# A change to a kernel

A Trainium2 kernel in raw Bass. Each change is traced through the code before it is run; then its result is given, and at the end why.

## The inputs

From the reference program:

~~~python
D_MODEL = 1024
BATCH = 1
SEQ = 2048
DEPTH = 1
DEC_BATCH = 8
DEC_SEQ = 16
PAST_LEN = 256
CHUNK = 64
LEFT_CHUNKS = 8
LEFT_CONTEXT = LEFT_CHUNKS * CHUNK
MIX_WIDTH = D_MODEL
HEAD_DIM = 64
ATT_WIDTH = MIX_WIDTH // 2
RWKV_WIDTH = MIX_WIDTH - ATT_WIDTH
ATT_HEADS = ATT_WIDTH // HEAD_DIM
RWKV_HEADS = RWKV_WIDTH // HEAD_DIM
MAX_REL_DIST = 128
DECAY_LORA = 64
ICLR_LORA = 64
RMS_EPS = 1e-6
GN_EPS = 64e-5
ATT_COLS = 4 * ATT_WIDTH
RWKV_SHIFT_COLS = 3 * RWKV_WIDTH + DECAY_LORA + ICLR_LORA
IN_COLS = ATT_COLS + RWKV_SHIFT_COLS + RWKV_WIDTH
kernel_name = 'hymba_chunkattn_rwkv7_stream_step'
F32 = jnp.float32
_drawn_inputs = setup_inputs
def setup_inputs(seed: int = 0) -> dict:
    key = jax.random.key(seed)
    ks = jax.random.split(key, 24)
    n = lambda i, shape: jax.random.normal(ks[i], shape, F32)
    win = min(LEFT_CONTEXT, PAST_LEN)
    return {
        'x_prompt': n(0, (BATCH, SEQ, D_MODEL)),
        'x_sample': n(1, (DEC_BATCH, DEC_SEQ, D_MODEL)),
        'cache_attn_k': n(2, (DEPTH, DEC_BATCH, ATT_HEADS, win, HEAD_DIM)),
        'cache_attn_v': n(3, (DEPTH, DEC_BATCH, ATT_HEADS, win, HEAD_DIM)),
        'state_rwkv_wkv': 0.1 * n(4, (DEPTH, DEC_BATCH, RWKV_HEADS, HEAD_DIM, HEAD_DIM)),
        'state_rwkv_shift': n(5, (DEPTH, DEC_BATCH, 1, RWKV_SHIFT_COLS)),
        'norm_gain': 1.0 + 0.05 * n(6, (DEPTH, D_MODEL)),
        'w_in': n(7, (DEPTH, D_MODEL, IN_COLS)) * D_MODEL ** -0.5,
        'q_norm_gain': 1.0 + 0.05 * n(8, (DEPTH, HEAD_DIM)),
        'k_norm_gain': 1.0 + 0.05 * n(9, (DEPTH, HEAD_DIM)),
        'rel_pos_bias': 0.1 * n(10, (DEPTH, ATT_HEADS, 2 * MAX_REL_DIST + 1)),
        'shift_mix': jax.random.uniform(ks[11], (DEPTH, RWKV_SHIFT_COLS), F32),
        'decay_base': jax.random.uniform(ks[12], (DEPTH, RWKV_WIDTH), F32, -6.0, -1.0),
        'decay_lora_up': 0.1 * n(13, (DEPTH, DECAY_LORA, RWKV_WIDTH)),
        'iclr_base': 0.1 * n(14, (DEPTH, RWKV_WIDTH)),
        'iclr_lora_up': n(15, (DEPTH, ICLR_LORA, RWKV_WIDTH)) * ICLR_LORA ** -0.5,
        'key_remove_scale': 0.85 + 0.05 * n(16, (DEPTH, RWKV_WIDTH)),
        'key_iclr_scale': 1.0 + 0.05 * n(17, (DEPTH, RWKV_WIDTH)),
        'bonus_scale': 0.1 * n(18, (DEPTH, RWKV_HEADS, HEAD_DIM)),
        'out_norm_gain': 1.0 + 0.05 * n(19, (DEPTH, RWKV_WIDTH)),
        'out_norm_bias': 0.01 * n(20, (DEPTH, RWKV_WIDTH)),
        'w_out': n(21, (DEPTH, MIX_WIDTH, D_MODEL)) * MIX_WIDTH ** -0.5,
    }
def setup_inputs(seed=0):
    import zlib
    import numpy as np
    out = dict(_drawn_inputs(seed))
    spreads = {}
    factors = {'q_norm_gain': 8.0, 'rel_pos_bias': 8.0, 'out_norm_gain': 3.085, 'out_norm_bias': 23.124}
    for name, (base, spread) in spreads.items():
        noise = np.random.default_rng([zlib.crc32(name.encode()), seed]).standard_normal(out[name].shape)
        drawn = base * np.exp(spread * noise) if base else spread * noise
        out[name] = __import__('jax').numpy.asarray(drawn.astype(out[name].dtype))
    for name, factor in factors.items():
        out[name] = (out[name] * factor).astype(out[name].dtype)
    return out
~~~

## The kernel

This version passes the check below. Parts that the changes do not touch are left out, as marked.

~~~python
import math
from contextlib import ExitStack
import concourse.bass as bass
from concourse import mybir
F32 = mybir.dt.float32
F32R = mybir.dt.float32r
ACT = mybir.ActivationFunctionType
ALU = mybir.AluOpType
AX_X = mybir.AxisListType.X
P = 128
D = 1024
KT = D // P
HD = 64
H = 8
PAIRS = H // 2
AW = H * HD
TILES = 16
DEC = TILES
NS, SL = 8, 16
# ... lines 20 to 25 left out
CH = 64
# ... lines 27 to 31 left out
def wait(eng, sem, value):
    if isinstance(value, int) and value <= 0:
        return
    eng.wait_ge(sem, value)
# ... lines 36 to 49 left out
SHARED_W = 37376
AT_X, AT_W, AT_XT, AT_RAW, AT_TEMP = 0, 16384, 24576, 28672, 30720
AT_XS0, AT_CONSTS = AT_XT, AT_XT + SHIFT_COLS
AT_XS1, AT_PARAMS, AT_GATE_X = AT_W, AT_W + 2 * D, AT_W + 4 * D
AT_SPARE = AT_W + 4 * D - AW - P
SHIFT_W0, GT = 4, 4
SIZES = (4, 4, 3, 3, 3)
XS_BLOCKS, V_BLOCKS = (0, 1, 2, 3, 4, 5, 6, 7, 12), (8, 9, 10, 11)
XS_TILES = len(XS_BLOCKS)
# ... lines 59 to 62 left out
        at = 5 if g == 0 else 0
# ... lines 64 to 71 left out
class Shared:
    def __init__(self, nc, ctx):
        self.nc = nc
        self.base = (nc.sbuf_base + 31) // 32 * 32
        ctx.enter_context(nc.sbuf_tensor("slab", [P, SHARED_W], F32))
        def sem(name):
            return ctx.enter_context(nc.semaphore("n_" + name))
# ... lines 79 to 88 left out
        self.silu_ready, self.z_ready = sem("silu_ready"), sem("z_ready")
# ... lines 90 to 109 left out
def attention_phase(nc, io, shared):
    with ExitStack() as ctx:
        def sb(name, shape, dt=F32):
            return ctx.enter_context(nc.sbuf_tensor("a_" + name, shape, dt))
        held = []
        def sem(name):
            held.append(ctx.enter_context(nc.semaphore("a_" + name)))
            return held[-1]
        def bank(name, n=1):
            return ctx.enter_context(nc.psum_tensor("a_ps_" + name, [P, n * 512], F32))
# ... lines 120 to 123 left out
        def at(name, shape, word, dt=F32):
            return shared.place("a_" + name, shape, word, dt)
# ... lines 126 to 140 left out
        rstd, row = sb("rstd", [P, DEC + 1]), sb("row", [P, P])
# ... lines 142 to 147 left out
        small = sb("small", [P, 80])
# ... lines 149 to 153 left out
        ps_proj, ps_s, ps_p, ps_turn, ps_out = bank("proj"), bank("s", 3), bank("p", 2), bank("turn"), bank("out")
# ... lines 155 to 541 left out
        def _(pe):
# ... lines 543 to 576 left out
            def scores(t, c):
# ... lines 578 to 585 left out
                def product(e, a, b, out):
                    half, r = slice(e * HD, (e + 1) * HD), ring(t, a)
# ... lines 588 to 669 left out
WIDTHS = (4, 8, 16, 32, 64)
# ... lines 671 to 680 left out
    for mode, size in (("p", CH), ("s", SL)):
        same = s // size == t // size
# ... lines 683 to 698 left out
def rwkv_projection_phase(nc, io, shared):
    with ExitStack() as ctx:
        def sb(name, shape, dt=F32):
            return ctx.enter_context(nc.sbuf_tensor("j_" + name, shape, dt))
        held = []
        def sem(name):
            held.append(ctx.enter_context(nc.semaphore("j_" + name)))
            return held[-1]
        def at(name, shape, word, dt=F32):
            return shared.place("j_" + name, shape, word, dt)
# ... lines 709 to 730 left out
        ps = [ctx.enter_context(nc.psum_tensor(f"j_ps{i}", [P, GT * P], F32)) for i in range(2)]
# ... lines 732 to 1028 left out
    at = [next(r, None) for r in runs]
    while any(a is not None for a in at):
        i = min((a, i) for i, a in enumerate(at) if a is not None)[1]
        at[i] = next(runs[i], None)
def rwkv_phase(nc, io, shared):
    with ExitStack() as ctx:
        def sb(name, shape, dt=F32):
            return ctx.enter_context(nc.sbuf_tensor("r_" + name, shape, dt))
        held = []
        def sem(name):
            held.append(ctx.enter_context(nc.semaphore("r_" + name)))
            return held[-1]
# ... lines 1041 to 1045 left out
        PW = PAIRS * P
# ... lines 1047 to 1049 left out
        NCH = P // CH
        UNITS = NCH * PAIRS
        NB = NS // NCH
        def at(name, shape, word, dt=F32):
            return shared.place("r_" + name, shape, word, dt)
# ... lines 1055 to 1058 left out
        TEMPS = ("sig", "acc", "inv_g", "a_gate", "kk", "kk_n", "fac", "kmod", "bmul", "rk", "bt", "kt", "w_mat")
        sig, acc, inv_g, a_gate, kk, kk_n, fac, kmod, bmul, rk, bt, kt, w_temp = (at(n, [P, PW], AT_TEMP + i * PW) for i, n in enumerate(TEMPS))
# ... lines 1061 to 1064 left out
        late = sb("late", [P, 4 * NCH * PAIRS * 2 * CH])
        LATE = NCH * PAIRS * 2 * CH
# ... lines 1067 to 1069 left out
        ar = [sb("ar", [P, PAIRS, NCH, 2, CH])[:], second(0).rearrange("p (c n k l) -> p c n k l", c=PAIRS, n=NCH, k=2)]
        g_last = sb2("g_last", [P, PAIRS, NS])
        v_tok, v_swap, k_swap, b_tok = (sb2(n, [P, UNITS, HD]) for n in ("v_tok", "v_swap", "k_swap", "b_tok"))
        km, bm = ([sb(n, [P, UNITS, 2, CH])[:], second(i).rearrange("p (m k l) -> p m k l", m=UNITS, k=2)]
                  for i, n in ((1, "km"), (2, "bm")))
        bonus = sb2("bonus", [P, UNITS])
# ... lines 1076 to 1081 stand in the diff
        (w_hi, w_lo), (x_hi, x_lo), x_raw = shared.gate_w, shared.gate_x, shared.raw
        (out_hi, out_lo), z_gate, z_att, z = shared.out_w, shared.z_gate, shared.z_att, shared.z
        out_raw = x_raw + [at(f"out_raw{i}", [P, KT, P], AT_TEMP + (4 + i) * D) for i in range(2)]
        z_hi = [x_hi, at("z_hi1", [P, KT, P], AT_XS1, F32R)]
        z_lo = [x_lo, at("z_lo1", [P, KT, P], AT_XS1 + D, F32R)]
# ... lines 1087 to 1093 stand in the diff
        ar_of = late[:, 0:OF_AR].rearrange("p (c m b l) -> p c m b l", c=PAIRS, m=2, b=NB)
        v_of, u_of = (late[:, OF_AR + i * OF_TOK:OF_AR + (i + 1) * OF_TOK].rearrange("p (c b d) -> p c b d", c=PAIRS, b=NB)
                      for i in range(2))
# ... lines 1097 to 1108 stand in the diff
        lora_w = param("lora")
        gn = param("out_norm").rearrange("p (j c d) -> p j c d", j=2, c=PAIRS)
        def spread(ap, n):
            return ap.rearrange("p (k o) -> p k o", o=1).broadcast_to([P, ap.shape[1], n])
# ... lines 1113 to 1116 left out
        def heads(ap):
            return ap.rearrange("p (h d) -> p h d", h=H)
        def pair_cols(c):
            return slice(c * P, (c + 1) * P)
        def half(i):
            return slice(i * HD, (i + 1) * HD)
        def unit(n, c):
            return n * PAIRS + c
        def cols(n, c):
            return slice(unit(n, c) * HD, (unit(n, c) + 1) * HD)
        def chunk(n):
            return slice(n * CH, (n + 1) * CH)
        def units_of(n):
            return slice(n * PAIRS, (n + 1) * PAIRS)
        def cols_of(n):
            return slice(n * PAIRS * HD, (n + 1) * PAIRS * HD)
# ... lines 1133 to 1135 left out
        gate_stored, w_hi_ready, w_lo_ready, x_hi_ready, x_lo_ready = sems2("gate_stored"), shared.gate_w_hi, shared.gate_w_lo, shared.gate_x_hi, shared.gate_x_lo
        set_up, head_sums_ready = sem("set_up"), sem("head_sums_ready")
        JOBS = ("decay", "iclr", "kk_sum", "k_tok", "b_tok", "B0", "B1", "K0", "K1", "bonus")
# ... lines 1139 to 1148 stand in the diff
        z_opened, z_gated, z_turned, z_hi_ready, z_lo_ready = sem("z_opened"), sem("z_gated"), sem("z_turned"), sem("z_hi_ready"), sem("z_lo_ready")
        y_summed, y_added = sem("y_summed"), sem("y_added")
# ... lines 1151 to 1154 left out
        JOB_ORDER = ((("bonus", -1), ("decay", 0), ("k_tok", -1), ("B0", -1), ("B1", -1)),
                     (("iclr", 0), ("b_tok", -1), ("K0", -1), ("K1", -1), ("kk_sum", 0)))
        LEVELS = {"p": len(WIDTHS), "s": len(WIDTHS) - 2}
        LP = LEVELS["p"]
        LEVEL_AT, CHAIN_AT = 4.1, (20.5, 26.85)
# ... lines 1160 to 1186 left out
        def was_read(eng, t, name):
            eng.wait_ge(job_read[name], t + 1)
        def need(eng, t, *names):
            for n in names:
                eng.wait_ge(ready[n], t + 1)
# ... lines 1192 to 1216 left out
        def tiles(eng, front, back, mix=nothing, tail=nothing, gates=nothing, first_gates=nothing, out=nothing):
# ... lines 1218 to 1242 left out
        def v_arrived(eng, t, u):
            eng.wait_ge(v_loaded[u], 48 * (t // 2 + 1))
# ... lines 1245 to 1370 left out
        def _(pool):
# ... lines 1372 to 1392 left out
                nc.gpsimd.tensor_tensor(c4(kmod[:]), xs[u][:, 4:8], c4(fac[:]), ALU.mult).then_inc(ready["kmod"], 1)
# ... lines 1394 to 1399 left out
                nc.gpsimd.tensor_tensor(rk[:], rk[:], kmod[:], ALU.mult).then_inc(ready["rkr"], 1)
# ... lines 1401 to 1403 left out
                nc.gpsimd.tensor_tensor(bmul[:], kk_n[:], a_gate[:], ALU.mult).then_inc(ready["bmul"], 1)
# ... lines 1405 to 1427 left out
                            nc.gpsimd.tensor_tensor(halves, halves, base, ALU.add).then_inc(ready["y_based"], 1)
# ... lines 1429 to 1431 left out
            def tail(t, u, mode):
# ... lines 1433 to 1442 left out
                nc.gpsimd.tensor_tensor(heads(y_tok[:]), heads(y_tok[:]), spread(y_rstd, HD), ALU.mult).then_inc(ready["y_scaled"], 1)
# ... lines 1444 to 1448 left out
                nc.gpsimd.tensor_tensor(halves, halves, gain, ALU.mult).then_inc(ready["y_gained"], 1)
                yield 12.5
                need(pool, t, "y_gained")
                nc.gpsimd.tensor_tensor(halves, halves, base, ALU.add).then_inc(ready["y_based"], 1)
                yield 14.1
                need(pool, t, "y_based", "v_bonus")
                nc.gpsimd.tensor_tensor(y_tok[:], y_tok[:], y_sq[:], ALU.add).then_inc(ready["out"], 1)
            def split_x(t):
                for i in range(2):
                    ks = slice(4 * i, 4 * i + 4)
                    pool.wait_ge(x_hi_ready, 2 * t + i + 1)
                    nc.gpsimd.tensor_tensor(x_lo[:, ks, :], x_raw[t % 2][:, ks, :], x_hi[:, ks, :].bitcast(F32), ALU.subtract).then_inc(x_lo_ready, 1)
# ... lines 1461 to 1464 left out
            def out(t, u, mode):
                yield 0.9
                for k in range(2):
                    pool.wait_ge(shared.out_w_hi, k + 1)
                    nc.gpsimd.tensor_tensor(out_lo[:, k, :], out_raw[k][:].rearrange("p k n -> p (k n)"), out_hi[:, k, :].bitcast(F32),
                                            ALU.subtract).then_inc(shared.out_w_lo, 1)
            tiles(pool, front, back, mix, tail, gates, out=out)
        @block.scalar
        def _(act):
            act.wait_ge(set_up, 5)
            def mix(t, u, mode):
# ... lines 1476 to 1482 left out
                ps, read = written(act, t, "decay")
# ... lines 1484 to 1488 left out
                ps, read = written(act, t, "iclr")
# ... lines 1490 to 1497 left out
            def front(t, u, mode):
# ... lines 1499 to 1514 left out
                wait(act, ready["ps_y"], t - 1)
# ... lines 1516 to 1519 left out
                for name, buf in (("k_tok", k_swap), ("b_tok", b_tok)):
                    if name == "k_tok":
                        yield 14
                        ps, read = written(act, t, "bonus")
                        nc.scalar.activation(bonus[u][:], ps[:, 0:2 * UNITS].rearrange("p (m o) -> p m o", o=2)[:, :, 0], ACT.Copy).then_inc(read, 1)
# ... lines 1525 to 1536 stand in the diff
                    nc.scalar.activation(rhs[:, units_of(n)].rearrange("p m d -> p (m d)"), ps_rhs[:, cols_of(n)], ACT.Copy).then_inc(rhs_ready, 1)
# ... lines 1538 to 1544 stand in the diff
                past(act, t, "out")
                nc.scalar.activation(y_sq[:], y_tok[:], ACT.Square).then_inc(ready["y_sq"], 1)
                yield 8.3
                need(act, t, "y_var")
                nc.scalar.activation(y_rstd, y_var, ACT.Ln, scale=1.0 / HD, bias=gn_eps).then_inc(ready["y_log"], 1)
                need(act, t, "y_log")
                nc.scalar.activation(y_rstd, y_rstd, ACT.Exp, scale=-0.5).then_inc(ready["y_rstd"], 1)
            def split_x(t):
                act.wait_ge(gate_x_loaded[t % 2], 16 * (t // 2 + 1))
                wait(act, gate_written, 2 * t)
                for i in range(2):
                    ks = slice(4 * i, 4 * i + 4)
                    nc.scalar.activation(x_hi[:, ks, :], x_raw[t % 2][:, ks, :], ACT.Copy).then_inc(x_hi_ready, 1)
            def copy_gates(t, j):
# ... lines 1559 to 1562 left out
                nc.scalar.activation(gate_out[j][:], ps_gate[:], ACT.Copy).then_inc(gate_copied, 1)
# ... lines 1564 to 1570 left out
            def first_gates(t, u, mode):
                for i in range(4, 8 if t == 0 else 4):
# ... lines 1573 to 1575 left out
                    nc.scalar.activation(w_hi[:, j, ks, :], gate_block(x_raw[i % 2][:]), ACT.Copy).then_inc(w_hi_ready, 1)
# ... lines 1577 to 1585 left out
            def out(t, u, mode):
                def split_w(k):
# ... lines 1588 to 1590 left out
                    nc.scalar.activation(out_hi[:, k, :], out_raw[k % 4][:].rearrange("p k n -> p (k n)"), ACT.Copy).then_inc(shared.out_w_hi, 1)
                def round_z(n, i):
                    act.wait_ge(z_turned, 2 * n + i + 1)
                    nc.scalar.activation(z_hi[n][:, 4 * i:4 * i + 4, :].rearrange("p k n -> p (k n)"), ps_job[i][:], ACT.Copy).then_inc(z_hi_ready, 1)
# ... lines 1595 to 1626 left out
        def _(dve):
# ... lines 1628 to 1630 left out
            def mix(t, u, mode):
# ... lines 1632 to 1641 left out
                last.then_inc(ready["fac"], 1)
# ... lines 1643 to 1645 left out
                nc.vector.tensor_tensor(kk_lo[:], kk_sq[:], kk_hi[:].bitcast(F32), ALU.subtract).then_inc(ready["kk_lo"], 1)
                yield 32.45
                ps, read = written(dve, t, "kk_sum")
                past(dve, t, "ahat", "bmul")
                nc.vector.tensor_scalar(kk_n[:], ps[:], 1e-24, None, ALU.max).then_inc(read, 1)
# ... lines 1651 to 1660 left out
            def front(t, u, mode):
# ... lines 1662 to 1670 left out
                wait(dve, ready["ps_y"], t - 1)
                scaled(u, 0, c4(kk_n[:]), True, mode).then_inc(ready["ahat"], 1)
                yield 10.4
                r_arrived(dve, t, u)
                scaled(u, 1, xs[u][:, 0:4], False, mode).then_inc(ready["rhat"], 1)
# ... lines 1676 to 1678 left out
                nc.vector.scalar_tensor_tensor(out=bt[:], in0=bmul[:], scalar=-1.0, in1=inv_g[:], op0=ALU.mult,
                                               op1=ALU.mult).then_inc(ready["bt"], 1)
# ... lines 1681 to 1683 left out
                nc.vector.tensor_tensor(kt[:], kmod[:], inv_g[:], ALU.mult).then_inc(ready["kt"], 1)
# ... lines 1685 to 1687 left out
                nc.vector.tensor_copy(g_last[u][:, :, 0:k], runs(g_run, mode)[:, :, :, CH if mode == "p" else SL]).then_inc(ready["g_last"], 1)
                wait(dve, ready["ps_y"], t - 1)
                for name, out, n in (("B0", bm, 0), ("K0", km, 0), ("B1", bm, 1), ("K1", km, 1)):
                    yield GRAM_AT[n] + 1.2
                    ps, read = written(dve, t, name)
                    nc.vector.tensor_tensor(out[u][:, units_of(n)].rearrange("p c k l -> p c (k l)"), c4(ps[:]),
                                            repeated(const("gram", mode), PAIRS), ALU.mult).then_inc(read, 1)
                    if name == "K1":
                        yield 31.2
                        need(dve, t, "a_eye")
                        wait(dve, u_written, 2 * (t - 1))
                        nc.vector.tensor_tensor(z_mat[u][:], bm[u][:, :, 0, :], repeated(const("pairs"), UNITS), ALU.mult).then_inc(ready["z2"], 1)
                        yield 31.4
                        need(dve, t, "z2")
                        nc.vector.transpose(y_mat[u][:].rearrange("p m n -> p (m n)"), z_mat[u][:].rearrange("p m n -> p (m n)")).then_inc(ready["y2"], 1)
            def back(t, u, mode):
                L = LEVELS[mode]
                for l in range(L):
# ... lines 1706 to 1720 stand in the diff
                        dve.wait_ge(s_written, 2 * t + n + 1)
                        need(dve, t, "g_last")
                        nc.vector.tensor_tensor(state[:], state[:], ps_s[:, cols_of(n)].rearrange("p (c d) -> p c d", c=PAIRS),
                                                ALU.add).then_inc(s_added, 1)
                        dve.wait_ge(s_added, 2 * t + n + 1)
                        nc.vector.tensor_tensor(state[:], state[:], g_last[u][:, :, n:n + 1].broadcast_to([P, PAIRS, HD]),
                                                ALU.mult).then_inc(state_ready, 1)
                else:
                    yield LEVEL_AT * 3
                    need(dve, t, "ahat", "rhat")
                    need(dve, t - 1, "ps_y")
                    stream_cols = const("stream_cols").rearrange("p (o b l) -> p o b l", o=1, b=NB).broadcast_to([P, 2, NB, CH])
                    for n in range(NCH):
# ... lines 1734 to 1736 left out
                        for c in range(PAIRS):
                            src = ar[u][:, c, n].rearrange("p k (o l) -> p k o l", o=1).broadcast_to([P, 2, NB, CH])
                            nc.vector.tensor_tensor(ar_of[:, c], src, stream_cols, ALU.mult).then_inc(ar_masked, 1)
                if mode == "s":
                    need(dve, t, "g_last")
                    dve.wait_ge(states_loaded, 16)
                    for n in range(NCH):
# ... lines 1744 to 1752 stand in the diff
                        nc.vector.tensor_tensor(states[:, :, now, :], states[:, :, now, :], g_l, ALU.mult).then_inc(dec_state, 1)
            def tail(t, u, mode):
                yield 2
                need(dve, t, "ps_y")
# ... lines 1757 to 1766 stand in the diff
                    need(dve, t, "y_centred")
                    dve.wait_ge(u_written, 2 * (DEC + 1))
                    gain = gn[:, 0].rearrange("p (o c) d -> p o (c d)", o=1).broadcast_to([P, NCH, PAIRS * HD])
                    nc.vector.tensor_tensor(halves[0], halves[1], gain, ALU.mult).then_inc(ready["y_gained"], 1)
                yield 7.7
                need(dve, t, "y_sq")
                nc.vector.tensor_reduce(y_var, heads(y_sq[:]), AX_X, ALU.add).then_inc(ready["y_var"], 1)
                if mode == "s":
                    yield 8.8
                    need(dve, t, "y_rstd", "y_gained", "y_sq")
                    nc.vector.tensor_tensor(heads(y_tok[:]), rhs[:], spread(y_rstd, HD), ALU.mult).then_inc(ready["y_scaled"], 1)
                    need(dve, t, "y_scaled")
                    dve.wait_ge(ready["y_based"], TILES + 1)
                    nc.vector.tensor_tensor(y_tok[:], y_tok[:], w_temp[:], ALU.add).then_inc(ready["out"], 1)
            def first_gates(t, u, mode):
                for i in range(4, 8 if t == 0 else 4):
# ... lines 1783 to 1785 left out
                    nc.vector.tensor_tensor(w_lo[:, j, ks, :], gate_block(x_raw[i % 2][:]), w_hi[:, j, ks, :].bitcast(F32),
                                            ALU.subtract).then_inc(w_lo_ready, 1)
                if t == 1:
                    yield 31.6
                    dve.wait_ge(x_hi_ready, 4)
                    nc.vector.tensor_tensor(x_lo[:], x_raw[1][:], x_hi[:].bitcast(F32), ALU.subtract).then_inc(x_lo_ready, 2)
            def add_x(n, j):
                dve.wait_ge(y_summed, 2 * n + j + 1)
                dve.wait_ge(x_half_loaded[j], 16 * (n + 1))
                nc.vector.tensor_tensor(gate_out[j][:], gate_out[j][:], out_bank(j)[:], ALU.add).then_inc(y_added, 1)
            def out(t, u, mode):
                def split_w(k):
                    dve.wait_ge(shared.out_w_hi, k + 1)
                    nc.vector.tensor_tensor(out_lo[:, k, :], out_raw[k % 4][:].rearrange("p k n -> p (k n)"), out_hi[:, k, :].bitcast(F32),
                                            ALU.subtract).then_inc(shared.out_w_lo, 1)
# ... lines 1801 to 1803 left out
                def split_z(n, i):
                    dve.wait_ge(z_hi_ready, 2 * n + i + 1)
                    nc.vector.tensor_tensor(z_lo[n][:, 4 * i:4 * i + 4, :].rearrange("p k n -> p (k n)"), ps_job[i][:],
                                            z_hi[n][:, 4 * i:4 * i + 4, :].rearrange("p k n -> p (k n)").bitcast(F32), ALU.subtract).then_inc(z_lo_ready, 1)
# ... lines 1808 to 1831 left out
                for i in range(2):
                    yield 32 + 2 * i
                    dve.wait_ge(shared.z_first_hi, i + 1)
                    nc.vector.tensor_tensor(x_lo[:, 4 * i:4 * i + 4, :].rearrange("p k n -> p (k n)"), ps_job[1][:],
                                            x_hi[:, 4 * i:4 * i + 4, :].rearrange("p k n -> p (k n)").bitcast(F32), ALU.subtract).then_inc(shared.z_first_lo, 1)
# ... lines 1837 to 1841 left out
        def _(pe):
            all_units = [(n, c) for n in range(NCH) for c in range(PAIRS)]
            def turn_two(t, name, src, name_swap, src_swap):
                ps, done = free_bank(t, name)
# ... lines 1846 to 1855 left out
            def mix(t, u, mode):
# ... lines 1857 to 1869 left out
                pe.wait_ge(head_sums_ready, 1)
                need(pe, t, "kk_hi", "kk_lo")
# ... lines 1872 to 1886 stand in the diff
                turn_two(t, "b_tok", c4(bt[:]), "k_tok", c4(kt[:]))
                need(pe, t, "ahat", "rhat")
                for n in range(NCH):
# ... lines 1890 to 1892 left out
                    for c in range(PAIRS):
                        for g in range(2):
                            last_b = nc.tensor.matmul(ps_b[half(g), pair_cols(c)], c4(bt[:])[half(g), c, chunk(n)],
                                                      ar[u][half(g), c, n].rearrange("p k l -> p (k l)"), start=True, stop=True)
                        for g in range(2):
                            last_k = nc.tensor.matmul(ps_k[half(1 - g), pair_cols(c)], c4(kt[:])[half(g), c, chunk(n)],
                                                      ar[u][half(g), c, n].rearrange("p k l -> p (k l)"), start=True, stop=True)
                    last_b.then_inc(done_b, 1)
# ... lines 1901 to 1956 stand in the diff
                                                        start=False, stop=last_one and c == PAIRS - 1 and b == NB - 1)
                    return last
# ... lines 1959 to 1973 stand in the diff
                    return last
                def to_streams(n):
                    if n == 0:
                        was_read(pe, t, "k_tok")
                        was_read(pe, t, "b_tok")
                        wait(pe, s_added, 2 * t)
                    wait(pe, dec_added, n)
                    pe.wait_ge(v_masked, n + 1)
# ... lines 1982 to 1988 stand in the diff
                                                        of[src, c].rearrange("p b d -> p (b d)"), start=swap and c % 2 == 0, stop=not swap and c % 2 == 1)
                        if swap:
# ... lines 1991 to 1995 left out
                for n in range(NCH):
                    at = CHAIN_AT[n]
# ... lines 1998 to 2008 stand in the diff
                        yield 28.9
                        to_streams(0)
                    yield at + 2.4 if n == 0 else GRAM_AT[1] + 0.6
                    pe.wait_ge(rhs_ready, 2 * t + n + 1)
                    pe.wait_ge(z_ready, LP * t + L)
                    if n == 1 and mode == "p":
                        pe.wait_ge(s_added, 2 * t + 1)
                    solve(n)
                    yield (24.5, 30.9)[n]
                    pe.wait_ge(u_ready, 2 * t + n + 1)
# ... lines 2019 to 2026 left out
                last.then_inc(ready["ps_y"], 1)
# ... lines 2028 to 2105 left out
def output_phase(nc, io, shared):
    with ExitStack() as ctx:
        def sb(name, shape, dt=F32):
            return ctx.enter_context(nc.sbuf_tensor("o_" + name, shape, dt))
        def sem(name):
            return ctx.enter_context(nc.semaphore("o_" + name))
# ... lines 2112 to 2117 left out
        def at(name, shape, word, dt=F32):
            return shared.place("o_" + name, shape, word, dt)
        (w_hi, w_lo), g_tok, o_tok, z = shared.out_w, shared.z_gate, shared.z_att, shared.z
        z_hi, z_lo = ([shared.gate_x[m]] + [at(f"z_{n}{i}", [P, KT, P], AT_W + (2 * m + i) * D, F32R) for i in range(2)] for m, n in enumerate(("hi", "lo")))
        x_tok, y_tok = ([at(f"{n}{i}", [P, D], AT_W + (6 + 2 * m + i) * D) for i in range(2)] for m, n in enumerate(("x", "y")))
# ... lines 2123 to 2131 left out
        small = sb("small", [P, 8])
        neg_max, row_sum, row_inv, head_inv = small[:, 0:1], small[:, 1:2], small[:, 2:3], small[:, 4:6]
        ps_zT = ctx.enter_context(nc.psum_tensor("o_ps_zT", [P, D], F32))
        ps_y = [ctx.enter_context(nc.psum_tensor(f"o_ps_y{i}", [P, D], F32)) for i in range(2)]
        ps_s = ctx.enter_context(nc.psum_tensor("o_ps_s", [P, 512], F32))
        ps_o = ctx.enter_context(nc.psum_tensor("o_ps_o", [P, 512], F32))
        ident_zero, ident_ready = sem("ident_zero"), sem("ident_ready")
        w_lo_ready, g_loaded, o_loaded, gate_ready, z_ready = shared.out_w_lo, shared.g_loaded, shared.o_loaded, shared.silu_ready, shared.z_ready
        x_loaded, y_stored = ([sem(f"{n}{i}") for i in range(2)] for n in ("x_loaded", "y_stored"))
        z_turned, z_hi_ready, z_lo_ready = sem("z_turned"), sem("z_hi_ready"), sem("z_lo_ready")
        y_summed, y_ready = sem("y_summed"), sem("y_ready")
# ... lines 2143 to 2256 left out
        def _(dve):
# ... lines 2258 to 2266 left out
            def add(t, j):
# ... lines 2268 to 2270 left out
                cols = slice(j * 512, (j + 1) * 512)
                dve.wait_ge(y_summed, 2 * t + j + 1)
                nc.vector.tensor_tensor(y_tok[t % 2][:, cols], ps_y[t % 2][:, cols], x_tok[t % 2][:, cols], ALU.add).then_inc(y_ready, 1)
            def place_queries():
                dve.wait_ge(new_loaded, 16 * 6)
                dve.wait_ge(q_zero, 1)
                for i in range(2):
                    half = slice(i * HD, (i + 1) * HD)
# ... lines 2279 to 2321 left out
        def _(pe):
# ... lines 2323 to 2329 left out
            def products(t, j, k):
                cols = slice(j * 512, (j + 1) * 512)
# ... lines 2332 to 2353 left out
            def weigh_values(b):
                pe.wait_ge(pT_ready, b + 1)
                wait(pe, o_ready, b)
                for s in range(DK + 1):
                    for c in range(PAIRS):
                        cols = slice(c * P, (c + 1) * P)
# ... lines 2360 to 2469 left out
~~~

## The check

Each version is built for the chip and then run in the instruction-level simulator with its race detector on. The run must end, and the outputs must be finite and agree with the reference within bounds. A version can fail by a data race, a semaphore race, a deadlock, NaN or inf, wrong values, a read of memory that it has not written, or a refusal by the build. The simulator fills memory that was never written with NaN and refuses most reads of bytes that still belong to an earlier tile.

## Change 1, to the kernel above

~~~diff
--- before.py
+++ after.py
@@ -1076,6 +1076,7 @@
         z_mat, y_mat = ([sb(n, [P, UNITS, CH])[:], second(3, i, 2).rearrange("p (m l) -> p m l", m=UNITS)]
                         for i, n in enumerate(("z_mat", "y_mat")))
         w_mat = w_temp[:].rearrange("p (m l) -> p m l", m=UNITS)
+        z_cross, y_cross = at("z_cross", [P, PAIRS, CH], AT_XS1 + XS_TILES * P + PW + P)[:], at("y_cross", [P, PAIRS, CH], AT_SPARE - PAIRS * CH)[:]
         rhs, u_tok = sb("rhs", [P, UNITS, HD]), sb("u_tok", [P, UNITS, HD])
         state = sb("state", [P, PAIRS, HD])
         states = at("states", [P, PAIRS, NS, HD], AT_GATE_X + 2 * D)
@@ -1087,7 +1088,7 @@
         gate_out = sb2("gate_out", [P, AW])
         y_tok, y_sq = sb("y_tok", [P, AW]), at("y_sq", [P, AW], AT_SPARE)
         small = sb("small", [P, 40])
-        y_sum, y_mean, y_var, y_rstd = (small[:, 8 * i:8 * i + 8] for i in range(4))
+        y_sum, y_var, y_rstd = (small[:, 8 * i:8 * i + 8] for i in range(3))
         gn_eps, ln_back = small[:, 32:33], small[:, 33:34]
         OF_AR = PAIRS * 2 * NB * CH
         OF_TOK = PAIRS * NB * HD
@@ -1097,12 +1098,22 @@
         def bank(name):
             return ctx.enter_context(nc.psum_tensor("r_ps_" + name, [P, 512], F32))
         ps_job = [bank("job0"), bank("job1")]
-        ps_w, ps_q, ps_s = bank("w"), bank("q"), bank("s")
+        ps_level, ps_s = ctx.enter_context(nc.psum_tensor("r_ps_level", [P, NCH * 512], F32)), bank("s")
         ps_rhs, ps_y, ps_gate = bank("rhs"), bank("y"), bank("gate")
         def const(name, mode=None):
             at, n = CONST_AT[name if mode is None else f"{name}_{mode}"]
             return consts[:, at:at + n]
         ident = const("ident")
+        level_banks = ps_level[:].rearrange("p (n k w) -> p n k w", n=NCH, k=2)
+        ps_w, ps_q = level_banks[:, :, 0, :], level_banks[:, :, 1, :]
+        ps_u, ps_streams = ps_level[:, 0:512], ps_level[:, 512:1024]
+        CROSSED = 1
+        def crossed_z(t):
+            return y_mat[1][:, 0:PAIRS, :] if t == DEC else z_cross
+        def side(n, g):
+            return 1 - g if n == CROSSED else g
+        def level_cols(n, c):
+            return slice(n * 512 + c * CH, n * 512 + (c + 1) * CH)
         def param(name):
             at, n = PARAM_AT[name]
             return params[:, at:at + n]
@@ -1139,10 +1150,11 @@
         job_written, job_read = ({n: sem(f"{n}_{what}") for n in JOBS} for what in ("written", "read"))
         ready = {n: sem(n + "_ready") for n in (
             "tanh", "acc", "g_run", "inv_g", "g_last", "kk", "kk_sq", "kk_hi", "kk_lo", "kk_log", "rnorm", "kk_n",
-            "ahat", "rhat", "fac", "kmod", "bmul", "bt", "kt", "rk", "rkr", "a_eye", "z2", "y2",
-            "y_sum", "y_mean", "y_centred", "y_sq", "y_var", "y_log", "y_rstd", "y_scaled", "y_gained", "y_based",
+            "ahat", "rhat", "fac", "kmod", "bmul", "bt", "kt", "rk", "rkr", "a_eye", "z2", "y2", "z2_crossed",
+            "y_sum", "y_centred", "y_sq", "y_var", "y_log", "y_rstd", "y_scaled", "y_gained", "y_based",
             "v_bonus", "out", "ps_y")}
         w_written, w_ready, q_written, z_ready, y_ready = sem("w_written"), sem("w_ready"), sem("q_written"), sem("z_ready"), sem("y_ready")
+        y_crossed = sem("y_crossed")
         rhs_written, rhs_ready, u_written, u_ready = sem("rhs_written"), sem("rhs_ready"), sem("u_written"), sem("u_ready")
         s_written, s_added, state_ready, o_stored = sem("s_written"), sem("s_added"), sem("state_ready"), shared.o_stored
         go_loaded, x_half_loaded, y_stored = sems2("go_loaded"), sems2("x_half_loaded"), shared.y_stored
@@ -1525,12 +1537,25 @@
                     yield {"k_tok": 22.9, "b_tok": 24.1}[name]
                     ps, read = written(act, t, name)
                     nc.scalar.activation(buf[u][:].rearrange("p m d -> p (m d)"), ps[:], ACT.Copy).then_inc(read, 1)
+                yield 31.3
+                need(act, t, "z2")
+                for g in range(2):
+                    last = nc.scalar.activation(crossed_z(t)[half(1 - g)], z_mat[u][half(g), units_of(CROSSED), :], ACT.Copy)
+                last.then_inc(ready["z2_crossed"], 1)
             def back(t, u, mode):
                 for l in range(LEVELS[mode] - 1):
                     yield LEVEL_AT * l + 3.2
                     act.wait_ge(q_written, LP * t + l + 1)
                     wait(act, z_ready, LP * t + l)
-                    nc.scalar.activation(y_mat[u][:].rearrange("p m n -> p (m n)"), ps_q[:], ACT.Copy).then_inc(y_ready, 1)
+                    nc.scalar.activation(y_mat[u][:].rearrange("p (n m) l -> p n (m l)", n=NCH), ps_q, ACT.Copy).then_inc(y_ready, 1)
+                    act.wait_ge(y_ready, (LP - 1) * t + l + 1)
+                    for g in range(2):
+                        last = nc.scalar.activation(y_cross[half(1 - g)], y_mat[u][half(g), units_of(CROSSED), :], ACT.Copy)
+                    last.then_inc(y_crossed, 1)
+                l = LEVELS[mode] - 1
+                yield LEVEL_AT * l + 3.2
+                act.wait_ge(q_written, LP * t + l + 1)
+                nc.scalar.activation(z_mat[u][:].rearrange("p (n m) l -> p n (m l)", n=NCH), ps_q, ACT.Copy).then_inc(z_ready, 1)
                 for n in range(NCH):
                     yield CHAIN_AT[n] + 0.7
                     act.wait_ge(rhs_written, 2 * t + n + 1)
@@ -1538,7 +1563,7 @@
                     yield (23.7, 30)[n]
                     act.wait_ge(u_written, 2 * t + n + 1)
                     past(act, t, "ps_y")
-                    nc.scalar.activation(u_tok[:, units_of(n)].rearrange("p m d -> p (m d)"), ps_w[:, cols_of(n)], ACT.Copy).then_inc(u_ready, 1)
+                    nc.scalar.activation(u_tok[:, units_of(n)].rearrange("p m d -> p (m d)"), ps_u[:, cols_of(n)], ACT.Copy).then_inc(u_ready, 1)
             def tail(t, u, mode):
                 yield 4
                 need(act, t, "y_centred")
@@ -1706,15 +1731,16 @@
                     level = repeated(const("levels")[:, l * CH:(l + 1) * CH], UNITS)
                     yield LEVEL_AT * l + 1.2
                     dve.wait_ge(w_written, LP * t + l + 1)
-                    nc.vector.tensor_tensor(w_mat, heads(ps_w[:]), level, ALU.mult).then_inc(w_ready, 1)
-                    yield LEVEL_AT * l + (4 if l < L - 1 else 3.2)
+                    nc.vector.tensor_tensor(w_mat.rearrange("p (n m) l -> p n m l", n=NCH), ps_w.rearrange("p n (m l) -> p n m l", m=PAIRS),
+                                            level.rearrange("p (n m) l -> p n m l", n=NCH), ALU.mult).then_inc(w_ready, 1)
                     if l < L - 1:
+                        yield LEVEL_AT * l + 4
                         dve.wait_ge(y_ready, (LP - 1) * t + l + 1)
-                        nc.vector.transpose(z_mat[u][:].rearrange("p m n -> p (m n)"),
-                                            y_mat[u][:].rearrange("p m n -> p (m n)")).then_inc(z_ready, 1)
-                    else:
-                        dve.wait_ge(q_written, LP * t + l + 1)
-                        nc.vector.tensor_copy(z_mat[u][:].rearrange("p m n -> p (m n)"), ps_q[:]).then_inc(z_ready, 1)
+                        nc.vector.transpose(z_mat[u][:, units_of(1 - CROSSED), :].rearrange("p m l -> p (m l)"),
+                                            y_mat[u][:, units_of(1 - CROSSED), :].rearrange("p m l -> p (m l)"))
+                        dve.wait_ge(y_crossed, (LP - 1) * t + l + 1)
+                        nc.vector.transpose(crossed_z(t).rearrange("p m l -> p (m l)"),
+                                            y_cross.rearrange("p m l -> p (m l)")).then_inc(z_ready, 1)
                 if mode == "p":
                     for n in range(NCH):
                         yield (25.3, 31.7)[n]
@@ -1744,9 +1770,9 @@
                         yield (28, 43)[n]
                         dve.wait_ge(dec_written, n + 1)
                         now = slice(n * NB, (n + 1) * NB)
-                        for i, ps in enumerate((ps_s, ps_q)):
+                        for i, ps in enumerate((ps_s[:], ps_streams)):
                             x = states[:, 2 * i:2 * i + 2, now, :].rearrange("p c b d -> p c (b d)")
-                            last = nc.vector.tensor_tensor(x, x, ps[:].rearrange("p (c w) -> p c w", c=2), ALU.add)
+                            last = nc.vector.tensor_tensor(x, x, ps.rearrange("p (c w) -> p c w", c=2), ALU.add)
                         last.then_inc(dec_added, 1)
                         dve.wait_ge(dec_added, n + 1)
                         g_l = g_last[u][:, :, now].rearrange("p c (b o) -> p c b o", o=1).broadcast_to([P, PAIRS, NB, HD])
@@ -1757,10 +1783,9 @@
                 past(dve, t, "y_centred")
                 nc.vector.tensor_reduce(y_sum, heads(ps_y[:]), AX_X, ALU.add).then_inc(ready["y_sum"], 1)
                 need(dve, t, "y_sum")
-                nc.vector.tensor_scalar(y_mean, y_sum, 1.0 / HD, None, ALU.mult).then_inc(ready["y_mean"], 1)
-                need(dve, t, "y_mean")
                 wait(dve, o_stored, 64 * t)
-                nc.vector.tensor_tensor(heads(y_tok[:]), heads(ps_y[:]), spread(y_mean, HD), ALU.subtract).then_inc(ready["y_centred"], 1)
+                nc.vector.scalar_tensor_tensor(out=heads(y_tok[:]), in0=spread(y_sum, HD), scalar=-1.0 / HD, in1=heads(ps_y[:]),
+                                               op0=ALU.mult, op1=ALU.add).then_inc(ready["y_centred"], 1)
                 halves = [ap.rearrange("p (n w) -> p n w", n=NCH) for ap in (rhs[:].rearrange("p m d -> p (m d)"), y_tok[:])]
                 if mode == "s":
                     yield 2.2
@@ -1872,15 +1897,23 @@
                 ps, done = free_bank(t, "kk_sum")
                 nc.tensor.matmul(ps[:], head_sums[:], kk_hi[:], start=True, stop=False)
                 nc.tensor.matmul(ps[:], head_sums[:], kk_lo[:], start=False, stop=True).then_inc(done, 1)
+            def value(t, u, kind, n, c, out):
+                for g in range(2):
+                    nc.tensor.matmul(out[half(g), cols(n, c)], km[u][half(1 - g), unit(n, c), kind, :], v_swap[u][half(1 - g), unit(n, c), :],
+                                     start=c == 0 and (n == 0 or kind == 0), stop=False)
             def front(t, u, mode):
                 yield 11.5
                 pe.wait_ge(shared.consts_loaded, 16)
                 need(pe, t, "rkr")
                 ps, done = free_bank(t, "bonus")
+                if t > 0:
+                    wait(pe, ready["y_centred"], t - 1)
                 for n, c in all_units:
                     for g in range(2):
                         last = nc.tensor.matmul(ps[half(g), 2 * unit(n, c):2 * unit(n, c) + 2], c4(rk[:])[half(g), c, chunk(n)],
                                                 const("head_ones")[half(g), g * HD:g * HD + 2], start=True, stop=True)
+                    if t > 0:
+                        value(t - 1, 1 - u, 1, n, c, ps_y)
                 last.then_inc(done, 1)
                 yield 21.8
                 need(pe, t, "kt", "bt")
@@ -1901,56 +1934,57 @@
                     last_k.then_inc(done_k, 1)
             def back(t, u, mode):
                 L = LEVELS[mode]
-                def value(kind, n, c, out):
-                    for g in range(2):
-                        nc.tensor.matmul(out[half(g), cols(n, c)], km[u][half(1 - g), unit(n, c), kind, :], v_swap[u][half(1 - g), unit(n, c), :],
-                                         start=c == 0 and (n == 0 or kind == 0), stop=False)
                 def from_key(n, c):
                     for g in range(2):
                         nc.tensor.matmul(ps_s[half(g), cols(n, c)], k_swap[u][half(1 - g), unit(n, c), :], v_swap[u][half(1 - g), unit(n, c), :],
                                          start=c == 0, stop=False)
+                def first_values(t, u, c):
+                    if c == 0:
+                        wait(pe, rhs_ready, 2 * t)
+                        was_read(pe, t, "K0")
+                        v_arrived(pe, t, u)
+                    value(t, u, 0, 0, c, ps_rhs)
                 for l in range(L):
                     yield LEVEL_AT * l
                     if l == 0:
-                        need(pe, t, "a_eye", "z2", "y2")
+                        if t == 0:
+                            for c in range(PAIRS):
+                                first_values(t, u, c)
+                        need(pe, t, "a_eye", "z2", "y2", "z2_crossed")
                         wait(pe, u_ready, 2 * t)
-                        was_read(pe, t, "K0")
                         was_read(pe, t, "K1")
-                        wait(pe, rhs_ready, 2 * t)
-                        v_arrived(pe, t, u)
                     else:
                         pe.wait_ge(y_ready, (LP - 1) * t + l)
-                    if l == L - 1:
-                        wait(pe, ready["y_centred"], t)
-                    if mode == "p" and l == 3:
-                        wait(pe, s_added, 2 * t)
-                    for n, c in all_units:
-                        if l == 0 and n == 0:
-                            value(0, 0, c, ps_rhs)
-                        if l == L - 1:
-                            value(1, n, c, ps_y)
-                        if mode == "p" and l == 3 and n == 0:
-                            from_key(0, c)
-                        for g in range(2):
-                            last = nc.tensor.matmul(ps_w[half(g), cols(n, c)], bm[u][half(g), unit(n, c), 0, :], y_mat[u][half(g), unit(n, c), :],
-                                                    start=True, stop=True)
+                    for c in range(PAIRS):
+                        for n in range(NCH):
+                            for g in range(2):
+                                last = nc.tensor.matmul(ps_level[half(side(n, g)), level_cols(n, c)], bm[u][half(g), unit(n, c), 0, :],
+                                                        y_mat[u][half(g), unit(n, c), :], start=True, stop=True)
                     last.then_inc(w_written, 1)
                     yield LEVEL_AT * l + 2.1
                     pe.wait_ge(w_ready, LP * t + l + 1)
                     wait(pe, z_ready, LP * t + l)
-                    for n, c in all_units:
-                        for g in range(2):
-                            z, w = z_mat[u][half(g), unit(n, c), :], w_mat[half(g), unit(n, c), :]
-                            last = nc.tensor.matmul(ps_q[half(g), cols(n, c)], z if l < L - 1 else w, w if l < L - 1 else z, start=True, stop=True)
+                    for c in range(PAIRS):
+                        for n in range(NCH):
+                            for g in range(2):
+                                at = half(side(n, g))
+                                z, w = crossed_z(t)[at, c, :] if n == CROSSED else z_mat[u][at, unit(n, c), :], w_mat[at, unit(n, c), :]
+                                q_cols = level_cols(n, PAIRS + c)
+                                last = nc.tensor.matmul(ps_level[half(g), q_cols], z if l < L - 1 else w, w if l < L - 1 else z, start=True, stop=True)
                     last.then_inc(q_written, 1)
                 def from_state(n, kind, out, last_one):
                     for c in range(PAIRS):
+                        if n == 0 and kind == 0:
+                            from_key(0, c)
                         for g in range(2):
                             last = nc.tensor.matmul(out[half(g), cols(n, c)], ar[u][half(g), c, n, kind, :], state[half(g), c, :],
                                                     start=False, stop=last_one and c == PAIRS - 1)
                     return last
                 def from_streams(n, kind, out, last_one):
                     for c in range(PAIRS):
+                        if n == 0 and kind == 0:
+                            for m in range(NCH):
+                                value(t, u, 1, c // 2, 2 * (c % 2) + m, ps_y)
                         for b in range(NB):
                             for g in range(2):
                                 last = nc.tensor.matmul(out[half(g), cols(n, c)], ar_of[half(g), c, kind, b, :], states[half(g), c, n * NB + b, :],
@@ -1959,15 +1993,17 @@
                 def solve(n):
                     for c in range(PAIRS):
                         if n == 0:
-                            value(0, 1, c, ps_rhs)
+                            value(t, u, 0, 1, c, ps_rhs)
                         elif mode == "p":
                             from_key(1, c)
                         for g in range(2):
-                            last = nc.tensor.matmul(ps_w[half(g), cols(n, c)], z_mat[u][half(g), unit(n, c), :], rhs[half(g), unit(n, c), :],
+                            last = nc.tensor.matmul(ps_u[half(g), cols(n, c)], z_mat[u][half(g), unit(n, c), :], rhs[half(g), unit(n, c), :],
                                                     start=True, stop=True)
                     last.then_inc(u_written, 1)
                 def read_out(n):
                     for c in range(PAIRS):
+                        if n == 1 and t < DEC:
+                            first_values(t + 1, 1 - u, c)
                         for g in range(2):
                             last = nc.tensor.matmul(ps_y[half(g), cols(n, c)], bm[u][half(g), unit(n, c), 1, :], u_tok[half(g), unit(n, c), :],
                                                     start=False, stop=n == NCH - 1 and c == PAIRS - 1)
@@ -1982,7 +2018,7 @@
                     pe.wait_ge(u_masked, n + 1)
                     for tok, of, swap in ((k_swap, v_of, True), (b_tok, u_of, False)):
                         for c in range(PAIRS):
-                            ps, at = (ps_s, ps_q)[c // 2], slice((c % 2) * NB * HD, (c % 2 + 1) * NB * HD)
+                            ps, at = (ps_s[:], ps_streams)[c // 2], slice((c % 2) * NB * HD, (c % 2 + 1) * NB * HD)
                             for g in range(2):
                                 src = half(1 - g) if swap else half(g)
                                 last = nc.tensor.matmul(ps[half(g), at], tok[u][src, unit(n, c), :],
@@ -1998,11 +2034,15 @@
                     yield at
                     if mode == "p":
                         wait(pe, state_ready, 2 * t + n)
+                        if n == 0:
+                            wait(pe, s_added, 2 * t)
                         from_state(n, 0, ps_rhs, True).then_inc(rhs_written, 1)
                         yield at + 0.5
                         from_state(n, 1, ps_y, False)
                     else:
                         pe.wait_ge(ar_masked, PAIRS * (n + 1))
+                        if n == 0:
+                            wait(pe, ready["y_centred"], t)
                         from_streams(n, 0, ps_rhs, True).then_inc(rhs_written, 1)
                         from_streams(n, 1, ps_y, False).then_inc(streams_read, 1)
                     if mode == "s" and n == 1:
~~~

### Trace

1. Hunks in order.
- `z_cross` (256 words at AT_XS1+1792) and `y_cross` (256 words at AT_W+3200) are added.
- `y_mean` goes; `y_var` and `y_rstd` move inside `small`.
- `ps_w` and `ps_q` become views of two-bank `ps_level`; `ps_u` is its bank 0 and `ps_streams` its bank 1.
- Semaphores `z2_crossed` and `y_crossed` are added, `y_mean` removed.
- ACT makes the crossed copies and the last-level `z_mat` copy; its `u_tok` copy reads `ps_u`.
- DVE masks through two-bank views and transposes each chunk separately; the stream add reads `ps_streams`.
- The centring becomes one `scalar_tensor_tensor`.
- PE: `value` kind 1 moves to `front(t)` or `from_streams`, `first_values` to `read_out(1)`, `from_key(0)` to `from_state`; the level products cross halves for n=1.

2. Banks: job0, job1, level (2), s, rhs, y and gate make 8, the whole PSUM. `level_cols(1,3)` is 704:768, and q for (1,3) is `level_cols(1,7)` = 960:1024. The views split 512 into k=2 by 256, so W is 0:256 and Q is 256:512 of each bank. These agree.

3. Do the crossed halves compute the same product? For n=1, g=0, W is `bm` rows 0:64 times `y_mat` rows 0:64, written to partitions 64:128. `w_mat` keeps that place. Q takes `at = half(1)` for both `crossed_z` and `w_mat`, which hold g=0 data, and writes `half(0)`. So `y_mat` returns uncrossed, and the last level gives `z_mat` uncrossed for `solve`. Both operands share start partitions. The mask is seen only as a constant slice; both halves already served 64-row units, so it must repeat by half.

4. Row tiles: bank 0 gets row g to half g in W and Q alike. Bank 1 gets row 0 to half 1 and row 1 to half 0 in both. No quadrant of a level bank has two row tiles within the levels.

5. W and Q now share a bank: can PE write while DVE or ACT reads it? Q waits `w_ready` LP*t+l+1, after the DVE read. The next W waits `y_ready`, after the ACT read. The final Q read increments `z_ready` to LP*t+L, and `solve` waits for exactly that before touching bank 0. The next tile's W waits `u_ready` 2t, after both `ps_u` reads. In mode s, `to_streams(0)` writes bank 1 after `solve(0)`'s `z_ready`; the ACT `ps_u` read is in bank 0. No conflict found.

6. `z_ready` has two incrementing engines. For t=0 DVE gives 1 to 4 and ACT gives 5. ACT waits `q_written` 5, which PE issues after `z_ready` 4. For t=1 DVE's sixth increment waits `y_crossed` 5, which ACT produces after its fifth `z_ready`. At t=16 the start is 80, then 81, 82 by DVE and 83 by ACT; `solve` waits 5*16+3=83. Ordered.

7. `y_cross` reuse: ACT writes at level l after `wait(act, z_ready, LP*t + l)`, and DVE's transpose reading it precedes that increment. Its source has `act.wait_ge(y_ready, (LP-1)*t+l+1)`: t=0,l=0 gives 1; t=7,l=2 gives 31; t=16,l=1 gives 66. Four per prompt tile and two at t=16 match. Both crossed copies run on ACT, a strict FIFO, and the increment is on the second.

8. `crossed_z` is not double buffered. Front of t writes it at 31.3 in the period that holds back of t-1 (the front's `ps_y` waits of t-1 fit that). ACT's own last-level wait on `q_written` LP*(t-1)+L stands at 19.6, earlier in its stream, so PE's last read is over. Inside the levels DVE overwrites it after `y_crossed`, itself after `q_written`. Level 0 has `need(... "z2_crossed")`.

9. At t=16 it is `y_mat[1][:,0:4]`. With LATE=1024 this appears to be late[3584:3840], inside `u_of` (3072:4096). Is `u_of` filled while the levels run? It comes from `u_tok`, after the levels; its writer is left out. `y_mat[1]`'s last tile-15 readers finished before `q_written` 80, which ACT passed.

10. `z_cross` covers 1792:2048 of the XS1 area and overlaps `z_lo1` (1024:2048). The switch at DEC removes use in that last period. `y_cross` ends at AT_SPARE. The params width between AT_W+2048 and 3200 is left out; `out_norm` is 512 words. Neither placement shows an overlap in time of use in print.

11. `value` kind 1 for prompt tile t-1 in front(t) at 11.5: its `y_centred` wait t-1 frees the bank from tile t-2. `km` was waited for through K0 in `first_values` and K1 at level 0. The first unit (0,0) starts the bank, the other units do not, and `from_state(0,1)` adds at 21.0. At t=16 the front handles tile 15. In `from_streams`, c=0..3 gives units (0,0),(0,1) through (1,2),(1,3), eight in all, after `y_centred` 16. The accumulation is intact.

12. `first_values(t+1)` in `read_out(1)` waits `rhs_ready` 2(t+1), already met by `solve(1)`'s wait 2t+2. It waits for K0's read: could that deadlock? DVE's K0 comes before its 31.2 step and hence before the 31.7 wait on `s_written`; PE's gram work precedes 30.9 by the yield order. The V load's issue is left out, but belongs to the same front. Tile 0 calls it before level 0. Its start clears only finished rhs sums. `solve(0)` starts chunk 1 after `rhs_ready` 2t+1, as the copy of chunk 0 requires.

13. `from_key(0)` starts `ps_s` after `s_added` 2t, and only in mode p. The old level-3 wait went with the block and reappears at `if n == 0`. `from_key(1)` retains 2t+1.

14. Centring: in0 is SBUF `y_sum` broadcast and in1 is PSUM, so one PSUM tensor input; -sum/64 + y equals y minus mean. `need y_sum` remains, so the statistic is not stale. `y_var` 8:16 and `y_rstd` 16:24 do not meet `gn_eps` at 32. The W mask has three free dimensions, and all writes to PSUM remain PE's.

15. DVE's first transpose carries no increment, but the second, in the same FIFO, does; PE waits on it. Source and destination differ. `z_mat` chunk 1 stays at its old value until ACT's last-level copy, and no level reads it in between.

16. Hidden users of the old names cannot be checked and do not decide. The riskiest new access is the single `z_cross` written in front(t) against PE's last read in back(t-1), closed by `act.wait_ge(q_written, LP * t + l + 1)` before the last-level copy. No fault follows from the printed lines, so the forecast is a pass, with the two placements the main doubt.

Verdict before the run: it passes the check (chance of passing: 80 in 100).

### Result

The version failed with a data race.

~~~text
PsumBankConflict: PSUM bank conflict (core 0): PE WRITE(r_ps_y) and the earlier PE WRITE(r_ps_y) both use PSUM bank 6, partitions 0-31, and nothing orders them: the earlier instruction is PE instruction #11489 and engine PE is only synchronized with PE instructions through #11414. PSUM collision: two Tensor Engine matmuls from different row tiles (stationary operands at SBUF partitions 64 and 0, tiling mode 64x64) write the same PSUM bank quadrant (partitions 0-63 and 0-63) without ordering. The PE array runs different row tiles of one tiling mode concurrently; on trn2 this is NRT error 1004 (PSUM_COLLISION) at 4 or more fp32 columns per matmul and silently wrong sums at 1-2 columns.
Prior Instruction I-21751 :  PE Matmult out=[dt.float32@r_ps_y_set+448:[[512, 64], [1, 64]]] in=[dt.float32@r_v_swap0_set+33216:[[512, 64], [1, 64]], dt.float32@r_km_set+66496:[[1024, 64], [1, 64]]] start_tensor_calc=False stop_tensor_calc=False tile_size=(64, 64) tile_position=(64, 0) 
Current Instruction I-21761 :  PE Matmult out=[dt.float32@r_ps_y_set:[[512, 64], [1, 64]]] in=[dt.float32@r_states_9045_set:[[2048, 64], [1, 64]], dt.float32@r_late_set+256:[[4096, 64], [1, 64]]] start_tensor_calc=False stop_tensor_calc=False tile_size=(64, 64) tile_position=(0, 0) 
~~~

## Trying a fix

The message names `ps_y` in bank 6: the prior write, at +448, comes from the row tile at 64; the current one, at +0, from row tile 0. In `from_streams(0, 0, ps_rhs, True)`, the new `value` calls end with unit (1,3). Its g=0 product reads `km` rows 64:128 and writes partitions 0:64: I-21751. Its g=1 product and 8 state products follow, then `from_streams(0, 1, ps_y, False)` opens from rows 0:64: I-21761. No wait stands between. The old last-level place had Q's `w_ready` wait after it. A repair needs PE to wait for completion of those values. `rhs_written` 2*t+1 sits on I-21760, after all of them, so waiting there suffices and retains the interleaving. Prompt tiles keep level waits between `value` and `from_state`; `solve(0)` and `read_out(1)` values likewise precede waits.

~~~diff
--- before.py
+++ after.py
@@ -2045,4 +2045,6 @@
                             wait(pe, ready["y_centred"], t)
                         from_streams(n, 0, ps_rhs, True).then_inc(rhs_written, 1)
+                        if n == 0:
+                            pe.wait_ge(rhs_written, 2 * t + 1)
                         from_streams(n, 1, ps_y, False).then_inc(streams_read, 1)
                     if mode == "s" and n == 1:
~~~

The wait targets 33 at t=16: two increments for each of 16 prompt tiles, plus the one just issued. PE has already issued that producer, so no cycle arises, and the next increment follows the wait. Matmuls finish in order, so its completion covers both row tiles' values. The remaining risk is a decode-period fault hidden until now, chiefly in the `z_cross`, `y_cross` or `y_mat[1]` placement; the printed order shows none. Chance of passing: 86 in 100.

The patched version passed the check.

The run confirms that the wait on `rhs_written`, 33 at t=16, removes the reported conflict and that no second fault shows in the check; the patched version was not run on a chip. It cures the fault and keeps every line of the change. What it gives up is overlap on PE: the kind-1 stream products of chunk 0 now also wait for the kind-0 products behind the last `value`. No other `value` that the change moved needs the same mending: in the printed order a wait stands between each and the next write of its bank and quadrant from the other row tile.

## Why change 1 failed

The rule is in the message and the PSUM page of the Trainium skill: different row tiles of one tiling mode may not write one bank quadrant unordered, even at disjoint columns. Before the change, PE's wait for `w_ready` protected these lines: DVE gives it only after `w_written`, whose matmul followed every value.

The skill measured such collisions as error 1004 on trn2, so a chip is exposed. Whether this pair, with nine matmuls between, overlaps there is not run.

The trace in hindsight. Step 11 went wrong. It followed the values into `from_streams`, checked the eight units, start flags and `y_centred`, and closed with "The accumulation is intact." It took PE program order as enough for two writers of `ps_y`.

Step 4 had asked the right question, but only of the level banks: "No quadrant of a level bank has two row tiles within the levels." Asked of `ps_y`, the printed operands answer it: `value` reads `half(1 - g)`, `from_streams` reads `half(g)`, and both write `out[half(g), ...]`. The block that the change removed stood before Q's wait for `w_ready`; the wait stays, but in the decode tile the values now come after it, an ordering that the trace did not list as lost.

Step 16 therefore ranked `z_cross` as riskiest while the moved `ps_y` writes were riskier, and its "No fault follows from the printed lines" was false: the two calls of `from_streams` stand in the diff with no wait between them. The patched version passed with `z_cross`, `y_cross` and the use of `y_mat[1]` left as the change placed them.

To carry over. When matmuls move on TensorE, note the operand start partitions of each writer of the same PSUM bank and quadrant. Where row tiles of one tiling mode differ, find a wait or an explicit drain issued between them that proves the earlier one complete, since queue order alone does not keep them apart.
